# A change to a kernel

A Trainium2 kernel in Tile. Each change is traced through the code before it is run; then its result is given, and at the end why.

## The inputs

From the reference program:

~~~python
D_MODEL = 1024
BATCH = 1
SEQ = 256
DEPTH = 2
N_MIXERS = 4
ALPHA = (2 * DEPTH) ** 0.25
BETA = (8 * DEPTH) ** -0.25
LN_EPS = 1e-5
ML_HEADS = 4
ML_DV = D_MODEL // ML_HEADS
ML_DK = ML_DV // 2
ML_CHUNK = 64
ML_IN = 2 * ML_HEADS * ML_DK + 2 * D_MODEL + 4 * ML_HEADS
GLA_HEADS = 4
GLA_DK = D_MODEL // 2 // GLA_HEADS
GLA_DV = D_MODEL // GLA_HEADS
GLA_RANK = 16
GLA_TAU = 16.0
GLA_CHUNK = 32
GLA_IN = 2 * GLA_HEADS * GLA_DK + 2 * D_MODEL + 2 * GLA_RANK
LRU_WIDTH = D_MODEL
LRU_BLOCKS = 4
LRU_BW = LRU_WIDTH // LRU_BLOCKS
CONV_WIDTH = 4
LRU_C = 8.0
LRU_IN = 2 * LRU_WIDTH
MLA_HEADS = 8
MLA_NOPE = 128
MLA_ROPE = 64
MLA_DV = 128
MLA_Q_RANK = 384
MLA_KV_RANK = 256
MLA_IN = MLA_Q_RANK + MLA_KV_RANK + MLA_ROPE
ROPE_THETA = 10000.0
Q_BLOCK = 128
N_EXPERTS = 16
EXPERT_FF = 1024
CAPACITY_FACTOR = 2
N_MLSTM = (DEPTH - 0 + N_MIXERS - 1) // N_MIXERS
N_GLA = (DEPTH - 1 + N_MIXERS - 1) // N_MIXERS
N_LRU = (DEPTH - 2 + N_MIXERS - 1) // N_MIXERS
HEAD_DIM = 64
def setup_inputs(seed=0):
    out = dict(first_inputs(seed))
    for name, value in second_inputs(seed + 1).items():
        if name != "x":
            out[name + "_2"] = value
    for name, value in third_inputs(seed + 2).items():
        if name != "x":
            out[name + "_3"] = value
    return out
def setup_inputs(seed=0):
    import zlib
    import numpy as np
    out = dict(_drawn_inputs(seed))
    spreads = {}
    factors = {'mlstm_norm_g': 3.41,
     'gla_norm_g': 3.893,
     'l0_norm_g_2': 4.005,
     'l0_nsa_gate_b_2': 5.298,
     'l0_cmp_pe_k_2': 8.0,
     'mem_norm_g_2': 8.0,
     'pool_scale_3': 2.822,
     'c_w_in_3': 5.794,
     'c_w_out_3': 5.714,
     'rel_bias_3': 8.0,
     'final_norm_3': 2.789}
    for name, (base, spread) in spreads.items():
        noise = np.random.default_rng([zlib.crc32(name.encode()), seed]).standard_normal(out[name].shape)
        drawn = base * np.exp(spread * noise) if base else spread * noise
        out[name] = jnp.asarray(drawn.astype(out[name].dtype))
    for name, factor in factors.items():
        out[name] = (out[name] * factor).astype(out[name].dtype)
    return out
~~~

## The kernel

This version passes the check below. Parts that the changes do not touch are left out, as marked.

~~~python
import math
from contextlib import ExitStack
import numpy as np
import concourse.bass as bass
import concourse.tile as tile
from concourse import mybir
from concourse._compat import with_exitstack
import concourse._compat as _compat
def _quiet(msg, *args, **kwargs):
    kwargs.pop("level", None)
_compat.warn_once_per_call_stack = _quiet
_compat.log.warn_once_per_call_stack = _quiet
# ... lines 13 to 21 left out
OP = mybir.AluOpType
AX = mybir.AxisListType
PSUM = bass.MemoryType.PSUM
D = 1024
T = 256
P = 128
NT = 2
# ... lines 29 to 95 left out
class Net:
# ... lines 97 to 106 left out
        self.ps = pool("ps", 8, space=PSUM)
# ... lines 108 to 111 left out
        self.ident = self.const.tile([P, P], F32, name="ident")
# ... lines 113 to 115 left out
        self.identb = self.const.tile([P, P], BF16, name="identb")
# ... lines 117 to 120 left out
        nc.vector.tensor_scalar(self.al, self.ident, ALPHA, None, op0=OP.mult)
# ... lines 122 to 126 left out
        self.raw, self.ready = {}, {}
# ... lines 128 to 169 left out
    def back(self, *gens):
        self.bg.extend(gens)
    def pump(self, n=1):
        for _ in range(n):
            while self.bg:
                try:
                    next(self.bg[0])
                    break
                except StopIteration:
                    self.bg.pop(0)
    def drain(self):
        while self.bg:
            self.pump()
    def bank(self, shape, dt=F32):
        return self.ps.tile(shape, dt, tag="ps", name="ps")
    def dense(self, xT, kt, n, evac):
        nc = self.nc
        xh, xl = xT
        ps = [self.bank([P, 512])[:, :n] for _ in range(NT)]
        k0 = 0
        while k0 < kt:
            m, wh, wl = self.piece(n)
            for k in range(m):
                kk = k0 + k
                for t in range(NT):
                    s = slice(t * P, (t + 1) * P)
                    nc.tensor.matmul(ps[t], xh[:, kk, s], wh[:, k], start=kk == 0, stop=False)
                    nc.tensor.matmul(ps[t], xh[:, kk, s], wl[:, k], start=False, stop=False)
                    nc.tensor.matmul(ps[t], xl[:, kk, s], wh[:, k], start=False, stop=kk == kt - 1)
            k0 += m
            if k0 == kt:
                for t in range(NT):
                    evac(t, ps[t])
            yield
    def dense_T(self, xT, kt, n, evac):
        nc = self.nc
        xh, xl = xT
        nt = n // P
        ps = [self.bank([P, 2, T]) for _ in range(0, nt, 2)]
        k0 = 0
        while k0 < kt:
            m, wh, wl = self.piece(n)
            for k in range(m):
                kk = k0 + k
                for j in range(nt):
                    o, s = ps[j // 2][:, j % 2], slice(j * P, (j + 1) * P)
                    kw = dict(skip_group_check=True)
                    nc.tensor.matmul(o, wh[:, k, s], xh[:, kk], start=kk == 0 and j % 2 == 0, stop=False, **kw)
                    nc.tensor.matmul(o, wh[:, k, s], xl[:, kk], start=False, stop=False, **kw)
                    nc.tensor.matmul(o, wl[:, k, s], xh[:, kk], start=False, stop=kk == kt - 1, **kw)
            k0 += m
            if k0 == kt:
                for j in range(0, nt, 2):
                    evac(j, ps[j // 2][:, :min(2, nt - j)])
            yield
# ... lines 225 to 227 left out
        ps = self.bank([n, T])
        k0 = 0
# ... lines 230 to 240 left out
    def out_begin(self, kt, residual=False):
        nc = self.nc
        ps = [[self.bank([P, 512]) for _ in range(2)] for _ in range(NT)]
        if residual:
            for c in range(2):
                for t in range(NT):
                    nc.tensor.matmul(ps[t][c], self.al, self.x[:, t, c * 512:(c + 1) * 512], start=True, stop=False)
        return dict(kt=kt, ps=ps, k=0, fresh=not residual)
    def out_feed(self, o, yT, nk, by_token=False):
        nc = self.nc
        yh, yl = yT
        n = nk if by_token else 1
        for j in range(0, nk, n):
            ws = []
            for i in range(n):
                m, wh, wl = self.piece(D, o["k"] + i + 1 < o["kt"])
                assert m == 1
                ws.append((wh[:, 0], wl[:, 0]))
            banks = [(t, c) for t in range(NT) for c in range(2)]
            for t, c in banks if by_token else sorted(banks, key=lambda b: b[1]):
                cs, s = slice(c * 512, (c + 1) * 512), slice(t * P, (t + 1) * P)
                for i, (wh, wl) in enumerate(ws):
                    first, last = o["k"] + i == 0 and o["fresh"], o["k"] + i == o["kt"] - 1
                    for w, y, f, l in ((wh, yh, first, False), (wl, yh, False, False), (wh, yl, False, last)):
                        nc.tensor.matmul(o["ps"][t][c], y[:, j + i, s], w[:, cs], start=f, stop=l)
            o["k"] += n
            yield
    def out_end(self, o, by=None):
        nc, x = self.nc, self.x
        for c in range(2):
            for t in range(NT):
                s = slice(c * 512, (c + 1) * 512)
                if by is None:
                    nc.vector.tensor_tensor(x[:, t, s], x[:, t, s], o["ps"][t][c], op=OP.add)
                else:
                    nc.vector.scalar_tensor_tensor(x[:, t, s], o["ps"][t][c], by[:, t:t + 1], x[:, t, s], op0=OP.mult, op1=OP.add)
# ... lines 277 to 280 left out
    def rsqrt(self, v, shape, eps, scale=1.0, pool=None):
# ... lines 282 to 284 left out
        nc.vector.tensor_scalar(s, v, scale, eps, op0=OP.mult, op1=OP.add)
# ... lines 286 to 297 left out
        ps = self.bank([P, T])
# ... lines 299 to 301 left out
    def xT_tiles(self):
        return tuple(self.xtp.tile([P, 8, T], F32R, tag=t, name=t) for t in ("xTh", "xTl"))
    def yT_tiles(self, pool, kt, bufs=2):
        return tuple(pool.tile([P, kt, T], F32R, tag=t, name=t, bufs=bufs) for t in ("yTh", "yTl"))
    def to_T(self, src, w, dst, gain=None, bias=None, raw=None):
# ... lines 307 to 339 left out
        mv = self.sm.tile([P, NT, 2], F32, tag="ln_mv", name="ln_mv")
# ... lines 341 to 366 left out
        nc.scalar.activation(e, e, AF.Exp, scale=-1.0)
        nc.scalar.activation(e, e, AF.Ln, bias=1.0)
# ... lines 369 to 372 left out
    def mlstm(self):
        nc, a, x = self.nc, self.a, self.x
        H, DK, DV = 4, 128, 256
        tri = self.tri
        with self.tc.tile_pool(name="ml", bufs=1) as po, self.tc.tile_pool(name="mlr", bufs=1, side="right") as pr:
# ... lines 378 to 387 left out
            qT = po.tile([P, H, T], F32, name="qT")
            kT = po.tile([P, H, T], F32, name="kT")
            sg = pr.tile([P, NT, D], F32, name="sg")
            hh = pr.tile([P, NT, D], F32, name="hh")
            mv = pr.tile([P, NT, H, 2], F32, name="mv")
            def ev_v(c):
                return lambda t, ps: nc.scalar.activation(v[:, t, 2 * c:2 * c + 2, :DV], ps.rearrange("p (h d) -> p h d", h=2), AF.Copy)
            def ev_o(c):
                s = slice(c * 512, (c + 1) * 512)
                def ev(t, ps):
                    nc.scalar.activation(sg[:, t, s], ps, AF.Sigmoid)
                    nc.gpsimd.tensor_tensor(sg[:, t, s], sg[:, t, s], ng[:, s], op=OP.mult)
# ... lines 400 to 454 left out
            W = [po.tile([P, 2, 384], F32, name=f"W{h}") for h in range(H)]
# ... lines 456 to 502 left out
    def heads_out(self, hh, mv, sg, H, DV):
# ... lines 504 to 506 left out
        full = self.xT_tiles()
        for h in range(H + 1):
            if h < H:
# ... lines 510 to 514 left out
                if h == 0:
                    self.drain()
# ... lines 517 to 521 left out
        self.drain()
        self.sums = op["ps"]
# ... lines 524 to 533 left out
    def gla(self):
        nc, a, x = self.nc, self.a, self.x
        H, DK, DV = 4, 128, 256
        with self.tc.tile_pool(name="gl", bufs=1) as po, self.tc.tile_pool(name="glr", bufs=1, side="right") as pr:
# ... lines 538 to 550 left out
            qT = po.tile([P, H, T], F32, name="qT")
            kT = po.tile([P, H, T], F32, name="kT")
# ... lines 553 to 563 left out
            def ev_v(c):
                return lambda t, ps: nc.scalar.activation(v[:, t, c * 512:(c + 1) * 512], ps, AF.Copy)
            def ev_o(c):
                s = slice(c * 512, (c + 1) * 512)
                def ev(t, ps):
                    nc.scalar.activation(sg[:, t, s], ps, AF.Silu)
                    nc.gpsimd.tensor_tensor(sg[:, t, s], sg[:, t, s], ng[:, s], op=OP.mult)
# ... lines 571 to 596 left out
            mv = pr.tile([P, NT, H, 2], F32, name="mv")
# ... lines 598 to 668 left out
    def moe(self, i, mem=False):
        nc, a, x = self.nc, self.a, self.x
        E, CAP, EX = 16, 32, 7
        with self.tc.tile_pool(name="moex", bufs=1, reuse_waits="tile") as px, \
                self.tc.tile_pool(name="moey", bufs=1, reuse_waits="tile") as py_, \
                self.tc.tile_pool(name="moe", bufs=1, reuse_waits="tile") as po:
# ... lines 675 to 732 left out
            mx = po.tile([P, NT], F32, name="mx")
# ... lines 734 to 831 left out
            def expert_mm(lhs, done):
                ps = [self.bank([P, 512]) for _ in range(2)]
                for _ in range(5):
                    s = next(it)
                    g, name, k0, nk, c0, n = steps[s]
# ... lines 837 to 888 left out
            self.drain()
# ... lines 890 to 917 left out
    def sum_sq(self, src, r2):
        nc = self.nc
        junk = self.bank([P, 512])
        for t in range(NT):
            for c in range(2):
                nc.scalar.activation(junk, src[:, t, c * 512:(c + 1) * 512], AF.Square,
                                     accum_out=r2[:, t, c:c + 1])
# ... lines 925 to 933 left out
    def prep(self):
        with self.tc.tile_pool(name="prep", bufs=1) as p:
            for _ in self.prepare(p):
                pass
    def prepare(self, p):
# ... lines 939 to 975 left out
        src = scr[:, :]
# ... lines 977 to 997 left out
        sums = self.const.tile([P, 2, 2, 16], F32, name="wrs")
# ... lines 999 to 1013 left out
    def mem(self, slot):
# ... lines 1015 to 1017 left out
        def run():
# ... lines 1019 to 1027 left out
            mT = tuple(slot(F32R).rearrange("p (k t) -> p k t", k=8) for _ in range(2))
            self.to_T(m, D, mT, gain=self.gains[:, 8])
            yield
            for k, v in self.mem_kv:
                yield from self.dense_T(mT, 8, 256, lambda j, ps: nc.scalar.activation(k[:, j:j + 2], ps, AF.Copy))
                yield from self.dense(mT, 8, 256, lambda t, ps: nc.vector.tensor_copy(v[:, t], ps))
        self.back(run())
    def pre(self, i, p):
        xT = self.xT_tiles()
        act, dve = self.to_T(self.x, D, xT, gain=self.gains[:, i])
# ... lines 1038 to 1049 stand in the diff
        return R
    def later(self, fn):
        fn()
        yield
# ... lines 1054 to 1104 stand in the diff
            for j in range(nb):
                nc.tensor.transpose(pt[:, j], pr[:, j * P:(j + 1) * P], self.ident)
            pT = p2.tile([P, 4, P], F32, tag="at_pT", name="at_pT", bufs=3)
# ... lines 1108 to 1126 stand in the diff
            if i > 1 and i % 2:
                value(i - 3)
            yield
            if 0 < i <= len(groups):
                turn(i - 1)
    def even_plan(self):
        w = self.a["l0_w_in_2"]
# ... lines 1134 to 1136 left out
    def even(self):
        nc, a = self.nc, self.a
        with self.tc.tile_pool(name="ev", bufs=1) as po, self.tc.tile_pool(name="ev2", bufs=2) as p2:
# ... lines 1140 to 1142 left out
            w1 = po.tile([P, 2560], F32, tag="big", name="w1")[:, :2048].rearrange("p (j l e) -> p j l e", j=2, l=16)
            pe = po.tile([P, 2, P], F32, tag="pe", name="pe")[:16]
            w2 = po.tile([64, 3, 64], F32, name="w2")
            for j, nm in enumerate("kv"):
# ... lines 1147 to 1155 left out
            zT = po.tile([P, 10, T], F32, name="zT")
            _, dve = self.to_T(self.x, D, xT, gain=self.gains[:, 19], bias=self.gains[:, 20],
# ... lines 1158 to 1162 left out
            def rot(dst, ps, t, nh):
                v = ps.rearrange("p (h a d) -> p h a d", a=2, d=32)
                o = dst.rearrange("p (h a d) -> p h a d", a=2, d=32)
                tm = p2.tile([P, 512], F32, tag="rot", name="rot")[:, :nh * 64].rearrange("p (h a d) -> p h a d", a=2, d=32)
                cb = cos[:, t][:, None, None, :].to_broadcast([P, nh, 2, 32])
                sb = sin[:, t][:, None, :].to_broadcast([P, nh, 32])
# ... lines 1169 to 1187 left out
            kdup = po.tile([P, NT, 2, 2, 2, 64], F32, tag="mkT", name="kdup")
            nvs = po.tile([P, NT, P], F32, name="nvs")
            nvw = po.tile([P, NT, P], F32, name="nvw")
            gates = po.tile([P, NT, 24], F32, name="gates")
            def dup(dst, t, ps):
                tmp = p2.tile([P, P], F32, tag="kd", name="kd")
                rot(tmp, ps, t, 2)
                src = tmp.rearrange("p (g d) -> p g d", g=2)
                nc.scalar.activation(dst[:, :, 0], src, AF.Copy)
                nc.gpsimd.tensor_copy(dst[:, :, 1], src)
            def ev1(t, ps):
                rt = r[:, t:t + 1]
                dup(kcvc[:, t, 0], t, ps[:, :128])
                for i in range(2):
                    nc.scalar.activation(kcvc[:, t, 1, :, i], ps[:, 128:256].rearrange("p (g d) -> p g d", g=2), AF.Copy, scale=rt)
                dup(kdup[:, t, 0], t, ps[:, 256:384])
                nc.scalar.activation(nvs[:, t], ps[:, 384:512], AF.Copy, scale=rt)
            def ev2(t, ps):
                dup(kdup[:, t, 1], t, ps[:, :128])
                nc.scalar.activation(nvw[:, t], ps[:, 128:256], AF.Copy, scale=r[:, t:t + 1])
                nc.vector.scalar_tensor_tensor(gates[:, t], ps[:, 256:280], r[:, t:t + 1], gb, op0=OP.mult, op1=OP.add)
            ksT, kwT = (po.tile([P, 2, T], F32, tag=n, name=n) for n in ("ksT", "kwT"))
            nqT, mqT = (po.tile([P, 4, T], F32, name=n) for n in ("nqT", "mqT"))
            def ev_z(k0):
                def ev(j, ps):
                    nc.vector.tensor_tensor(zT[:, k0 + j:k0 + j + 2], ps, R[:, None, :].to_broadcast([P, 2, T]), op=OP.mult)
                return ev
            def ev_e(j, ps):
                if j:
                    ev_z(8)(0, ps)
                else:
                    nc.vector.scalar_tensor_tensor(eqT, ps, 0.125, R[:, None, :].to_broadcast([P, 2, T]), op0=OP.mult, op1=OP.mult)
            nq_, g_nq = rotated()
            mq_, g_mq = rotated()
# ... lines 1222 to 1232 stand in the diff
                for g in range(2):
                    for t in range(NT):
                        nc.tensor.transpose(pt[:, g, t * P:(t + 1) * P], kcvc[:, t, j, g].rearrange("p a d -> p (a d)"), self.ident)
                for i in range(2):
                    s = slice(64 * i, 64 * i + 64)
                    for g in range(2):
                        src = pt[s, g]
                        nc.vector.tensor_copy(bl[s, j, :, g, :15], bass.AP(tensor=src.tensor, offset=src.offset + i,
                                                                            ap=[src.ap[0], [2, 16], [16, 15]]))
            pp = self.bank([P, 2, 16])
            for j in range(2):
                nc.tensor.transpose(pp[:, j], pe[:, j], self.ident[:16, :16])
            nc.vector.tensor_copy(bl[:, :, :, :, 15], pp[:, :, :, None].to_broadcast([P, 2, 16, 2]))
            turned(ksT, lambda t, j: kdup[:, t, 0, j].rearrange("p a d -> p (a d)"))
# ... lines 1247 to 1266 left out
            mv = po.tile([P, NT, 512], F32, tag="mv", name="mv")
            eqT = po.tile([P, 2, T], F32, tag="eq", name="eqT")
            turned(kwT, lambda t, j: kdup[:, t, 1, j].rearrange("p a d -> p (a d)"))
            mkT = po.tile([P, 4, T], F32, tag="mkT", name="mkT")
# ... lines 1271 to 1288 left out
            nsa = [self.bank([P, 4, P]) for _ in range(NT)]
            q_of = lambda h: nqT[64 * (h % 2):64 * (h % 2) + 64, h // 2]
            def compressed():
                ps = self.bank([P, NT, 8, 16])
                for t in range(NT):
                    for h in range(0, 8, 2):
                        nc.tensor.matmul(ps[:, t, h:h + 2], nqT[:, h // 2, t * P:(t + 1) * P], kcT[:, h // 4], start=True, stop=True)
                sc = po.tile([P, NT, 8, 16], F32, name="sc")
                cb = lambda j: cm[:, j][:, :, None, :].to_broadcast([P, NT, 8, 16])
                nc.vector.tensor_tensor(sc, cb(0), ps, op=OP.add)
                mx = po.tile([P, NT, 8], F32, name="cmx")
                nc.vector.tensor_reduce(mx, sc, axis=AX.X, op=OP.max)
                nc.vector.tensor_tensor(sc, sc, mx[:, :, :, None].to_broadcast([P, NT, 8, 16]), op=OP.subtract)
                nc.scalar.activation(sc, sc, AF.Exp)
                nc.vector.tensor_tensor(sc, sc, cb(1), op=OP.mult)
                nc.vector.tensor_reduce(mx, sc, axis=AX.X, op=OP.add)
                nc.vector.tensor_scalar(mx, mx, 1e-30, None, op0=OP.max)
                nc.vector.reciprocal(mx, mx)
                nc.vector.tensor_tensor(mx, mx, gates[:, :, :8], op=OP.mult)
                nc.vector.tensor_tensor(sc, sc, mx[:, :, :, None].to_broadcast([P, NT, 8, 16]), op=OP.mult)
                yield
                pt = self.bank([P, NT, P])
                for t in range(NT):
                    nc.tensor.transpose(pt[:, t], sc[:, t].rearrange("p h n -> p (h n)"), self.ident)
                pcT = po.tile([P, NT, P], F32, tag="pe", name="pcT")
                nc.vector.tensor_copy(pcT, pt)
                yield
                for t in range(NT):
# ... lines 1317 to 1357 stand in the diff
        v = lambda h: (w, 8, 2048 + h * 512, 512)
        o = lambda h, n=4: (wo[h * 512:h * 512 + n * P], n, 0, D)
        self.plan((w, 8, 6144, 512), *((w, 8, c, 512) for c in (0, 1024, 512, 1536)),
                  v(0), z(0), v(1), z(1), o(0), v(2), z(2), o(1), v(3), z(3), o(2), o(4, 2), o(3))
    def odd(self):
        nc, a = self.nc, self.a
        H, DV = 4, 512
        with self.tc.tile_pool(name="od", bufs=1) as po, self.tc.tile_pool(name="od2", bufs=2) as p2:
# ... lines 1366 to 1369 left out
            eqT, ezT = (po.tile([P, 2, T], F32, name=n) for n in ("eqT", "ezT"))
            def ev_e(j, ps):
                nc.scalar.activation(ezT if j else eqT, ps, AF.Copy, scale=1.0 if j else 0.125)
            qk = [po.tile([P, 8, T], F32, tag=f"rqk{i}", name=f"rqk{i}") for i in range(2)]
            cb = cos[:, None, :].to_broadcast([P, 2, T])
            def ev_rot(i, c):
                def ev(j, ps):
                    o = qk[i][:, 4 * c + j:4 * c + j + 2]
                    tm = p2.tile([P, 512], F32, tag="at_p", name="rt").rearrange("p (a t) -> p a t", a=2)
                    nc.vector.tensor_tensor(o, ps, cb, op=OP.mult)
                    nc.vector.tensor_tensor(tm[:, 0], ps[:, 1], sin, op=OP.mult)
                    nc.vector.tensor_tensor(tm[:, 1], ps[:, 0], sin, op=OP.mult)
                    nc.gpsimd.tensor_tensor(o[:, 0], o[:, 0], tm[:, 0], op=OP.subtract)
                    nc.gpsimd.tensor_tensor(o[:, 1], o[:, 1], tm[:, 1], op=OP.add)
# ... lines 1384 to 1386 left out
            W = [po.tile([P, 384], F32, name=f"W{h}") for h in range(H)]
# ... lines 1388 to 1401 left out
            def values(h):
                vv, w = v[h % 2], W[h]
# ... lines 1404 to 1408 left out
                mv = p2.tile([P, NT, 2], F32, tag="mv", name="mv")
# ... lines 1410 to 1416 left out
            def gate(h):
                for t in range(NT):
                    nc.gpsimd.tensor_tensor(ys[h][:, t], ys[h][:, t], sz[h % 2][:, t], op=OP.mult)
            def turn(h):
                yT = self.yT_tiles(p2, 4)
                self.to_T(ys.pop(h), DV, yT)
                return yT
            def done(t, ps):
                s = slice(t * P, (t + 1) * P)
                nc.vector.tensor_tensor(ezT[:, :, s], ezT[:, :, s], ps, op=OP.mult)
            half = lambda tl: (lambda h: tl[64 * (h % 2):64 * (h % 2) + 64, h // 2])
            mk, mv_ = self.mem_kv[1]
            self.back(self.dense_T(xT, 8, 512, ev_e), *(self.dense_T(xT, 8, 512, ev_rot(i, c)) for c in range(2) for i in range(2)))
            self.pump(4)
            R = self.spread(r, po)
            nc.vector.tensor_tensor(cos, self.xpos[0], R, op=OP.mult)
            nc.vector.tensor_tensor(sin, self.xpos[1], R, op=OP.mult)
            for z in (eqT, ezT):
# ... lines 1435 to 1441 stand in the diff
            scores(1)
            self.drain()
            self.back(g_v(0), g_z(0))
            self.pump(2)
            scores(2)
            scores(3)
# ... lines 1448 to 1450 left out
            for h in range(H):
                values(h)
                self.drain()
                gate(h)
                if h < 3:
                    self.back(g_v(h + 1))
                    self.pump(2)
                    yT = turn(h)
                    self.pump(2)
                    self.back(g_z(h + 1))
# ... lines 1461 to 1470 left out
            yT = turn(3)
            self.back(self.out_feed(op, yT, 4))
            self.drain()
            self.out_end(op)
    FF = tuple((c, min(512, 2816 - c)) for c in range(0, 2816, 512))
    def ffn_plan(self, which, layer):
        wg, wu, wd = (self.a[f"ffn{which}_w_{s}_3"][layer] for s in ("gate", "up", "down"))
# ... lines 1478 to 1487 left out
        xT = self.xT_tiles()
# ... lines 1489 to 1504 left out
    def ffn(self, which, layer):
        nc = self.nc
        with self.tc.tile_pool(name="ff", bufs=1) as po, self.tc.tile_pool(name="ff2", bufs=2) as p2:
            first = (which, layer) == (1, 0)
# ... lines 1509 to 1513 left out
            def gate(g):
                def ev(j, ps):
                    v = g[:, j:j + ps.shape[1]]
                    nc.vector.tensor_tensor(v, ps, R[:, None, :].to_broadcast(list(ps.shape)), op=OP.mult)
                    nc.scalar.activation(v, v, AF.Silu)
                return ev
            def up(g, hT):
                def ev(j, ps):
                    s = slice(j, j + ps.shape[1])
                    nc.vector.tensor_tensor(g[:, s], ps, g[:, s], op=OP.mult)
                    nc.scalar.activation(hT[0][:, s], g[:, s], AF.Copy)
                    nc.vector.tensor_tensor(hT[1][:, s], g[:, s], hT[0][:, s], op=OP.subtract)
# ... lines 1526 to 1530 left out
            for i, (c, m) in enumerate(self.FF):
# ... lines 1532 to 1540 left out
                if not i:
                    self.pump(6)
                    R = self.spread(r, po)
                    for fn, j, ps in early:
                        fn(j, ps)
                self.drain()
                next(prep, None)
                if prev:
# ... lines 1549 to 1553 left out
                    self.drain()
# ... lines 1555 to 1569 left out
        po = self.mix_pool.__enter__()
# ... lines 1571 to 1591 left out
    def mix(self):
# ... lines 1593 to 1595 left out
        with self.tc.tile_pool(name="mx", bufs=1) as po, self.tc.tile_pool(name="mx2", bufs=4) as p2:
# ... lines 1597 to 1600 left out
            def ev_gate(c):
                def ev(j, ps):
                    Rb = R[:, None, :].to_broadcast([P, 2, T])
                    s = sg[:, c + j:c + j + 2]
                    nc.vector.tensor_tensor(s, ps, Rb, op=OP.mult)
                    nc.scalar.activation(s, s, AF.Sigmoid)
                    nc.gpsimd.tensor_tensor(s, s, Rb, op=OP.mult)
                    nc.vector.tensor_tensor(z[:, c + j:c + j + 2, 32:], vals.pop(c + j), s, op=OP.mult)
# ... lines 1609 to 1647 left out
            def pool_branch():
# ... lines 1649 to 1655 left out
                for g in range(0, 4, 2):
                    pp = self.bank([P, 2, T])
                    for i in range(2):
                        nc.tensor.matmul(pp[:, i], pw[:, g + i], ypT[:, g + i], start=True, stop=True)
                        sc = cw[:, g + i, 34:35]
# ... lines 1661 to 1663 left out
            def weave(gen, k):
                for i, _ in enumerate(gen):
                    if i % 2 == 1 and i // 2 < k:
                        self.pump(1)
            self.pump(3)
            R = self.spread(r, po)
            self.pump(1)
            yT = self.yT_tiles(po, 8, 1)
# ... lines 1672 to 1692 left out
            self.drain()
# ... lines 1694 to 1700 left out
            self.drain()
# ... lines 1702 to 1707 left out
    def dsa(self):
        nc, a = self.nc, self.a
        with self.tc.tile_pool(name="ds", bufs=1) as po, self.tc.tile_pool(name="ds2", bufs=2) as p2:
# ... lines 1711 to 1713 left out
            bias = po.tile([P, 16, T], F32, name="bias")
            dst = self.t5[:, :]
            nc.gpsimd.dma_start(bias, bass.AP(tensor=dst.tensor, offset=dst.offset + 127,
                                              ap=[[16 * 384 - 1, P], [384, 16], [1, T]]))
            xT, r = self.pre(5, po)
            Rq = po.tile([P, T], F32, name="Rq")
            R = po.tile([P, T], F32, name="R")
            kw = po.tile([72, T], F32, name="kw")
            kiT = po.tile([P, T], F32, name="kiT")
            wi = po.tile([P, NT, 8], F32, name="wi")
            qiT = po.tile([P, 4, T], F32, name="qiT")
            qT = po.tile([P, 8, T], F32, name="qT")
            kT = po.tile([P, 8, T], F32, name="kT")
            v = po.tile([P, NT, D], F32, name="v")
            def ev_T(dst, c, s):
                sb = s[:, None, :].to_broadcast([P, 2, T])
                return lambda j, ps: nc.vector.tensor_tensor(dst[:, c + j:c + j + 2], ps, sb, op=OP.mult)
            def qkv(c):
                return (self.dense_T(xT, 8, 512, ev_T(qT, 4 * c, Rq)), self.dense_T(xT, 8, 512, ev_T(kT, 4 * c, R)),
                        self.dense(xT, 8, 512, lambda t, ps: nc.scalar.activation(v[:, t, c * 512:(c + 1) * 512], ps, AF.Copy,
                                                                                  scale=r[:, t:t + 1])))
            self.back(self.dense_S(xT, 8, 72, lambda ps: nc.scalar.activation(kw, ps, AF.Copy)), self.dense_T(xT, 8, 512, ev_T(qiT, 0, R)), *qkv(0), *qkv(1))
            self.pump(4)
            nc.scalar.activation(R, self.spread(r, po), AF.Copy)
            nc.vector.tensor_scalar(Rq, R, 0.125, None, op0=OP.mult)
            self.pump(1)
            pk = self.bank([P, T])
            for i in (0, 64):
                nc.tensor.matmul(pk[i:i + 64], self.ident[:64, :64], kw[:64], start=True, stop=True, tile_position=(0, i))
            nc.vector.tensor_tensor(kiT, pk, R, op=OP.mult)
            pw = self.bank([P, NT, 8])
            for t in range(NT):
                nc.tensor.transpose(pw[:, t], kw[64:, t * P:(t + 1) * P], self.ident[64:72, 64:72])
                nc.vector.tensor_scalar(wi[:, t], pw[:, t], r[:, t:t + 1], 512 ** -0.5, op0=OP.mult, op1=OP.mult)
            self.pump(1)
            mask = po.tile([P, NT, T], BF16, name="mask")
            def indexer():
                sc = []
                for t in range(NT):
                    wd = P * (t + 1)
                    per = 512 // wd
                    sc.append([po.tile([P, T], F32, name=f"sc{t}{j}")[:, :wd] for j in range(2)])
                    s0 = sc[t][0]
                    first = True
                    for b in range(0, 4, per):
# ... lines 1759 to 1763 left out
                        for p in range(2):
                            rl = p2.tile([P, 512], F32, tag="rl", name="rl")[:, :per * wd].rearrange("p (a n) -> p a n", a=per)
                            nc.scalar.activation(rl, pr[p], AF.Relu)
                            for i in range(per):
                                wc = wi[:, t, 2 * (b + i) + p:2 * (b + i) + p + 1]
                                if first:
                                    nc.vector.tensor_scalar(s0, rl[:, i], wc, None, op0=OP.mult)
                                    first = False
# ... lines 1772 to 1774 left out
                    nc.vector.tensor_tensor(s0, s0, neg256[:, T - wd:], op=OP.add)
                for i in range(8):
                    for t in range(NT):
                        top = p2.tile([P, 8], F32, tag="top", name="top")
                        nc.vector.max(out=top, in_=sc[t][i % 2])
                        nc.vector.match_replace(out=sc[t][1 - i % 2], in_to_replace=top, in_values=sc[t][i % 2], imm_value=-3.0e38)
                    yield
                for t in range(NT):
                    wd = P * (t + 1)
                    s0 = sc[t][0]
                    nc.vector.tensor_scalar(s0, s0, -2.0e38, NEG, op0=OP.is_gt, op1=OP.mult)
                    nc.vector.tensor_tensor(mask[:, t, T - wd:], s0, neg256[:, T - wd:], op=OP.min)
# ... lines 1787 to 1812 stand in the diff
        xg = self.xT_tiles()[0].bitcast(F32).rearrange("p a b -> p (a b)").rearrange("p (t d) -> p t d", t=NT)
        junk = self.bank([P, 512])
        for t in range(NT):
            s2 = self.sm.tile([P, NT, 2], F32, tag="s2", name="s2")[:, 0]
            for c in range(2):
                s = slice(c * 512, (c + 1) * 512)
                nc.vector.scalar_tensor_tensor(x[:, t, s], ps[t][c], by[:, t:t + 1], x[:, t, s], op0=OP.mult, op1=OP.add)
                nc.scalar.activation(junk, x[:, t, s], AF.Square, accum_out=s2[:, c:c + 1])
# ... lines 1821 to 1824 left out
            for c in range(2):
                s = slice(c * 512, (c + 1) * 512)
                if c or not t:
                    nc.scalar.activation(xg[:, t, s], xg[:, t, s], AF.Copy, scale=r)
# ... lines 1829 to 1871 left out
~~~

## The check

Each version is built for the chip and then run in the instruction-level simulator with its race detector on. The run must end, and the outputs must be finite and agree with the reference within bounds. A version can fail by a data race, a semaphore race, a deadlock, NaN or inf, wrong values, a read of memory that it has not written, or a refusal by the build. The simulator fills memory that was never written with NaN and refuses most reads of bytes that still belong to an earlier tile. Tile gives a tile its slot at its first write; tiles of one tag take their slots in the order in which the code first writes them, while other ready work may be reordered; a deadlock over slots is found when the kernel is built.

## Change 1, to the kernel above

~~~diff
--- before.py
+++ after.py
@@ -1038,12 +1038,16 @@
         self.front = dve[-1:]
         with self.tc.issue_after(act.ins):
             return xT, self.rstd(self.x, p)
-    def spread(self, r, p, scratch=None):
+    def diag(self, r, p, w=T, **kw):
+        dg = p.tile([P, w], F32, name="diag", **kw)[:, :T].rearrange("p (t n) -> p t n", t=NT)
+        for t in range(NT):
+            self.nc.vector.tensor_scalar(dg[:, t], self.ident, r[:, t:t + 1], None, op0=OP.mult)
+        return dg
+    def spread(self, r, p, dg=None):
         nc = self.nc
-        dg = p.tile([P, NT, P], F32, name="diag") if scratch is None else scratch
+        dg = dg or self.diag(r, p)
         pr = self.bank([P, NT, P])
         for t in range(NT):
-            nc.vector.tensor_scalar(dg[:, t], self.ident, r[:, t:t + 1], None, op0=OP.mult)
             nc.tensor.matmul(pr[:, t], self.tri[:, 2], dg[:, t], start=True, stop=True)
         R = p.tile([P, T], F32, name="spread")
         nc.vector.tensor_copy(R, pr.rearrange("p t n -> p (t n)"))
@@ -1054,51 +1058,53 @@
     def weave(self, gen, n=1):
         for _ in gen:
             self.pump(n)
-    def attend(self, p2, n, q_of, k_of, v_of, done=None, causal=True, mask=None, bias=None, gate=None, out=None):
+    def job(self, n, q_of, k_of, v_of, done=None, causal=True, mask=None, bias=None, gate=None, out=None,
+            ready=None):
+        return {k: v for k, v in locals().items() if k != "self"}
+    def attend(self, p2, *jobs):
         nc = self.nc
         groups = []
-        for t in range(NT):
-            wd = P * (t + 1) if causal else T
-            per = 512 // wd
-            for b in range(0, n // 2, per):
-                for par in range(2):
-                    groups.append((t, wd, [par + 2 * i for i in range(b, min(b + per, n // 2))]))
-        sums = [p2.tile([P, 8], F32, tag="at_sum", name="at_sum", bufs=4) for _ in range(NT)]
-        mx = [p2.tile([P, 8], F32, tag="at_mx", name="at_mx", bufs=4) for _ in range(NT)]
+        for jb in jobs:
+            for t in range(NT):
+                wd = P * (t + 1) if jb["causal"] else T
+                per, n = 512 // wd, jb["n"] // 2
+                for b in range(0, n, per):
+                    for par in range(2):
+                        groups.append((jb, t, wd, [par + 2 * i for i in range(b, min(b + per, n))]))
         kw = dict(skip_group_check=True)
-        prob, probT = {}, {}
-        sums_of, fresh = dict(enumerate(out or ())), {}
+        prob, probT, sums_of = {}, {}, {}
         def scores(i):
-            t, wd, hs = groups[i]
+            jb, t, wd, hs = groups[i]
             m = len(hs)
+            if jb["ready"]:
+                jb["ready"]("k")
             ps = self.bank([P, m, wd])
             for j, h in enumerate(hs):
-                nc.tensor.matmul(ps[:, j], q_of(h)[:, t * P:(t + 1) * P], k_of(h)[:, :wd], start=j == 0, stop=False, **kw)
-            if mask is not None:
-                nc.tensor.matmul(ps, self.identb, mask(t)[:, None, :].to_broadcast([P, m, wd]), start=False, stop=True, **kw)
-            elif causal:
+                nc.tensor.matmul(ps[:, j], jb["q_of"](h)[:, t * P:(t + 1) * P], jb["k_of"](h)[:, :wd], start=j == 0, stop=False, **kw)
+            if jb["mask"] is not None:
+                nc.tensor.matmul(ps, self.identb, jb["mask"](t)[:, None, :].to_broadcast([P, m, wd]), start=False, stop=True, **kw)
+            elif jb["causal"]:
                 nc.tensor.matmul(ps[:, :, wd - P:], self.identb, self.negb[:, 1][:, None, :].to_broadcast([P, m, P]),
                                  start=False, stop=True, **kw)
             pr = p2.tile([P, 512], F32, tag="at_p", name="at_p")
-            hc = slice(hs[0], hs[-1] + 1, 2)
-            if bias is None:
-                nc.vector.tensor_reduce(mx[t][:, hc], ps, axis=AX.X, op=OP.max, negate=True)
+            mx, rc = (p2.tile([P, 4], F32, tag=n, name=n, bufs=4)[:, :m] for n in ("at_mx", "at_sum"))
+            if jb["bias"] is None:
+                nc.vector.tensor_reduce(mx, ps, axis=AX.X, op=OP.max, negate=True)
             for j, h in enumerate(hs):
                 o, src, sc = pr[:, j * wd:(j + 1) * wd], ps[:, j], 1.0
-                if bias is not None:
-                    nc.vector.tensor_tensor_reduce(out=o, in0=ps[:, j], in1=bias(h, t, wd), scale=-1.0, scalar=3.0e38,
-                                                   op0=OP.add, op1=OP.min, accum_out=mx[t][:, h:h + 1])
+                if jb["bias"] is not None:
+                    nc.vector.tensor_tensor_reduce(out=o, in0=ps[:, j], in1=jb["bias"](h, t, wd), scale=-1.0, scalar=3.0e38,
+                                                   op0=OP.add, op1=OP.min, accum_out=mx[:, j:j + 1])
                     src, sc = o, -1.0
-                nc.scalar.activation(o, src, AF.Exp, scale=sc, bias=mx[t][:, h:h + 1], accum_out=sums[t][:, h:h + 1])
-            rc = sums[t][:, hc]
+                nc.scalar.activation(o, src, AF.Exp, scale=sc, bias=mx[:, j:j + 1], accum_out=rc[:, j:j + 1])
             nc.vector.reciprocal(rc, rc)
-            if gate is not None:
-                nc.vector.tensor_tensor(rc, rc, gate(t)[:, hc], op=OP.mult)
+            if jb["gate"] is not None:
+                nc.vector.tensor_tensor(rc, rc, jb["gate"](t)[:, hs[0]:hs[-1] + 1:2], op=OP.mult)
             pv = pr[:, :m * wd].rearrange("p (m w) -> p m w", m=m)
             nc.vector.tensor_tensor(pv, pv, rc[:, :, None].to_broadcast([P, m, wd]), op=OP.mult)
             prob[i] = pr
         def turn(i):
-            t, wd, hs = groups[i]
+            _, t, wd, hs = groups[i]
             nb = len(hs) * wd // P
             pr = prob.pop(i)
             pt = self.bank([P, nb, P])
@@ -1108,19 +1114,23 @@
             nc.vector.tensor_copy(pT[:, :nb], pt)
             probT[i] = pT
         def value(i):
-            t, wd, hs = groups[i]
-            first = t not in sums_of
-            if first:
-                sums_of[t] = self.bank([P, n // 2, P])
+            jb, t, wd, hs = groups[i]
+            key = id(jb), t
+            if jb["ready"]:
+                jb["ready"]("v")
+            first = jb["out"] is None and key not in sums_of
+            if key not in sums_of:
+                sums_of[key] = self.bank([P, jb["n"] // 2, P]) if first else jb["out"][t]
+            acc = sums_of[key]
             ns = wd // P
             for j in range(len(hs)):
                 for s in range(ns):
                     for par in range(2):
                         h = hs[j] + par
-                        nc.tensor.matmul(sums_of[t][64 * par:64 * par + 64, h // 2], v_of(h, s), probT[i + par][:, j * ns + s],
+                        nc.tensor.matmul(acc[64 * par:64 * par + 64, h // 2], jb["v_of"](h, s), probT[i + par][:, j * ns + s],
                                          start=first and j == s == 0, stop=False, tile_position=(0, 64 * par), **kw)
-            if done and (i + 2 == len(groups) or groups[i + 2][0] != t):
-                done(t, sums_of[t])
+            if jb["done"] and (i + 2 == len(groups) or groups[i + 2][:2] != (jb, t)):
+                jb["done"](t, acc)
         for i in range(len(groups) + 2):
             if i < len(groups):
                 scores(i)
@@ -1222,11 +1232,12 @@
             self.back(self.dense(xT, 8, 512, ev1), g_nq, self.dense(xT, 8, 280, ev2), g_mq)
             self.pump(2)
             r = self.rstd(self.x, po)
+            dg = self.diag(r, p2, w=512, tag="at_p")
             for t in range(NT):
                 for o, s in ((cos, self.rope[0]), (sin, self.rope[1])):
                     nc.vector.tensor_scalar(o[:, t], s[:, t], r[:, t:t + 1], None, op0=OP.mult)
             self.pump(6)
-            R = self.spread(r, po, p2.tile([P, 512], F32, tag="rot", name="dg")[:, :T].rearrange("p (t n) -> p t n", t=NT))
+            R = self.spread(r, po, dg)
             bl = po.tile([P, 2, 16, 2, 16], F32, tag="mv", name="bl")
             for j in range(2):
                 pt = self.bank([P, 2, T])
@@ -1317,41 +1328,44 @@
                     for k in range(4):
                         nc.tensor.matmul(nsa[t][:, k], vcb[:, 2 * k:2 * k + 2].rearrange("p h d -> p (h d)"), pcT[:, t],
                                          start=k == 0, stop=False, skip_group_check=True)
-            self.weave(compressed())
-            for br, (kT, vv) in enumerate(((ksT, nvs), (kwT, nvw))):
-                self.weave(self.attend(p2, 8, q_of, lambda h, kT=kT: kT[64 * (h % 2):64 * (h % 2) + 64, h // 4],
-                                       lambda h, s, vv=vv: vv[:, s, 64 * (h // 4):64 * (h // 4) + 64],
-                                       gate=lambda t, br=br: gates[:, t, 8 + 8 * br:16 + 8 * br], out=nsa))
-            self.drain()
-            full = self.xT_tiles()
-            y = po.tile([P, 2560], F32, tag="big", name="y").rearrange("p (k t) -> p k t", t=T)
-            op = self.out_begin(10)
+            half = lambda tl: (lambda h: tl[64 * (h % 2):64 * (h % 2) + 64, h // 2])
+            fed = {}
             def gated(k0, m):
                 def done(t, ps):
-                    s = slice(t * P, (t + 1) * P)
+                    if not fed:
+                        self.drain()
+                        fed.update(xT=self.xT_tiles(), op=self.out_begin(10),
+                                   y=po.tile([P, 2560], F32, tag="big", name="y").rearrange("p (k t) -> p k t", t=T))
+                        nc.scalar.activation(zT, zT, AF.Silu)
+                    s, y = slice(t * P, (t + 1) * P), fed["y"]
                     nc.vector.tensor_tensor(y[:, k0:k0 + m, s], zT[:, k0:k0 + m, s], ps, op=OP.mult)
+                    if t == NT - 1:
+                        h, l = (q[:, k0 % 8:k0 % 8 + m] for q in fed["xT"])
+                        for j in range(0, m, 2):
+                            s, d = y[:, k0 + j:k0 + j + 2], slice(j, j + 2)
+                            nc.scalar.activation(h[:, d], s, AF.Copy)
+                            nc.vector.tensor_tensor(l[:, d], s, h[:, d], op=OP.subtract)
+                        self.back(self.out_feed(fed["op"], (h, l), m))
                 return done
-            def feed(k0, m):
-                h, l = (q[:, k0 % 8:k0 % 8 + m] for q in full)
-                for j in range(0, m, 2):
-                    s, d = y[:, k0 + j:k0 + j + 2], slice(j, j + 2)
-                    nc.scalar.activation(h[:, d], s, AF.Copy)
-                    nc.vector.tensor_tensor(l[:, d], s, h[:, d], op=OP.subtract)
-                self.back(self.out_feed(op, (h, l), m))
-            nc.scalar.activation(zT[:, :4], zT[:, :4], AF.Silu)
-            nc.scalar.activation(zT[:, 4:], zT[:, 4:], AF.Silu)
-            for t in range(NT):
-                gated(0, 4)(t, nsa[t])
-            feed(0, 4)
-            half = lambda tl: (lambda h: tl[64 * (h % 2):64 * (h % 2) + 64, h // 2])
-            self.weave(self.attend(p2, 8, half(mqT), half(mkT), lambda h, s: mv[:, s, 64 * h:64 * h + 64], gated(4, 4)))
-            feed(4, 4)
+            def nsa_done(t, ps):
+                if t:
+                    for i in range(NT):
+                        gated(0, 4)(i, nsa[i])
+            jobs = [self.job(8, q_of, lambda h, kT=kT: kT[64 * (h % 2):64 * (h % 2) + 64, h // 4],
+                             lambda h, s, vv=vv: vv[:, s, 64 * (h // 4):64 * (h // 4) + 64],
+                             done=nsa_done if br else None,
+                             gate=lambda t, br=br: gates[:, t, 8 + 8 * br:16 + 8 * br], out=nsa)
+                    for br, (kT, vv) in enumerate(((ksT, nvs), (kwT, nvw)))]
             mk, mv_ = self.mem_kv[0]
-            self.weave(self.attend(p2, 4, half(eqT), half(mk), lambda h, s: mv_[:, s, 64 * h:64 * h + 64], gated(8, 2), causal=False))
+            jobs += [self.job(8, half(mqT), half(mkT), lambda h, s: mv[:, s, 64 * h:64 * h + 64], gated(4, 4)),
+                     self.job(4, half(eqT), half(mk), lambda h, s: mv_[:, s, 64 * h:64 * h + 64], gated(8, 2), causal=False)]
+            att, comp = self.attend(p2, *jobs), compressed()
+            for g in (comp, att, comp, att, comp):
+                next(g, None)
+                self.pump()
+            self.weave(att)
             self.drain()
-            feed(8, 2)
-            self.drain()
-            self.out_end(op)
+            self.out_end(fed["op"])
     def odd_plan(self):
         w, wo = self.a["l1_w_in_2"], self.a["l1_w_out_2"]
         z = lambda h: (w, 8, 4096 + h * 512, 512)
@@ -1435,7 +1449,7 @@
                 nc.vector.tensor_tensor(z, z, R[:, None, :].to_broadcast([P, 2, T]), op=OP.mult)
             nc.scalar.activation(ezT, ezT, AF.Silu)
             self.pump(3)
-            self.weave(self.attend(p2, 4, half(eqT), half(mk), lambda h, s: mv_[:, s, 64 * h:64 * h + 64], done, causal=False))
+            self.weave(self.attend(p2, self.job(4, half(eqT), half(mk), lambda h, s: mv_[:, s, 64 * h:64 * h + 64], done, causal=False)))
             self.pump(1)
             scores(0)
             self.pump(1)
@@ -1725,13 +1739,28 @@
             qT = po.tile([P, 8, T], F32, name="qT")
             kT = po.tile([P, 8, T], F32, name="kT")
             v = po.tile([P, NT, D], F32, name="v")
-            def ev_T(dst, c, s):
+            there = set()
+            def ev_T(dst, c, s, name=None):
                 sb = s[:, None, :].to_broadcast([P, 2, T])
-                return lambda j, ps: nc.vector.tensor_tensor(dst[:, c + j:c + j + 2], ps, sb, op=OP.mult)
+                def ev(j, ps):
+                    nc.vector.tensor_tensor(dst[:, c + j:c + j + 2], ps, sb, op=OP.mult)
+                    if j:
+                        there.add(name)
+                return ev
+            def ev_v(c):
+                def ev(t, ps):
+                    nc.scalar.activation(v[:, t, c * 512:(c + 1) * 512], ps, AF.Copy, scale=r[:, t:t + 1])
+                    if t:
+                        there.add(("v", c))
+                return ev
+            def ready(c):
+                def wait(name):
+                    while (name, c) not in there:
+                        self.pump()
+                return wait
             def qkv(c):
-                return (self.dense_T(xT, 8, 512, ev_T(qT, 4 * c, Rq)), self.dense_T(xT, 8, 512, ev_T(kT, 4 * c, R)),
-                        self.dense(xT, 8, 512, lambda t, ps: nc.scalar.activation(v[:, t, c * 512:(c + 1) * 512], ps, AF.Copy,
-                                                                                  scale=r[:, t:t + 1])))
+                return (self.dense_T(xT, 8, 512, ev_T(qT, 4 * c, Rq)), self.dense_T(xT, 8, 512, ev_T(kT, 4 * c, R, ("k", c))),
+                        self.dense(xT, 8, 512, ev_v(c)))
             self.back(self.dense_S(xT, 8, 72, lambda ps: nc.scalar.activation(kw, ps, AF.Copy)), self.dense_T(xT, 8, 512, ev_T(qiT, 0, R)), *qkv(0), *qkv(1))
             self.pump(4)
             nc.scalar.activation(R, self.spread(r, po), AF.Copy)
@@ -1787,26 +1816,26 @@
             self.weave(indexer())
             half = lambda tl: (lambda h: tl[64 * (h % 2):64 * (h % 2) + 64, h // 2])
             def att(c):
-                h, l = yT[c]
                 def done(t, ps):
+                    if c and not t:
+                        yT.append(tuple(q[:, 4:] for q in self.xT_tiles()))
+                    h, l = yT[c]
                     s = slice(t * P, (t + 1) * P)
                     nc.scalar.activation(h[:, :, s], ps, AF.Copy)
                     nc.vector.tensor_tensor(l[:, :, s], ps, h[:, :, s], op=OP.subtract)
+                    if t == NT - 1:
+                        if not c:
+                            self.drain()
+                            fed.append(self.out_begin(8))
+                        self.back(self.out_feed(fed[0], yT[c], 4))
                 q, k = half(qT[:, 4 * c:4 * c + 4]), half(kT[:, 4 * c:4 * c + 4])
-                return self.attend(p2, 8, q, k, lambda h, s: v[:, s, c * 512 + 64 * h:c * 512 + 64 * h + 64], done,
+                return self.job(8, q, k, lambda h, s: v[:, s, c * 512 + 64 * h:c * 512 + 64 * h + 64], done,
                                    mask=lambda t: mask[:, t, T - P * (t + 1):],
-                                   bias=lambda h, t, wd: bias[:, 8 * c + h, T - wd:])
-            yT = [self.yT_tiles(po, 4, 1)]
-            self.weave(att(0))
+                                   bias=lambda h, t, wd: bias[:, 8 * c + h, T - wd:], ready=ready(c))
+            yT, fed = [self.yT_tiles(po, 4, 1)], []
+            self.weave(self.attend(p2, att(0), att(1)))
             self.drain()
-            yT.append(tuple(q[:, 4:] for q in self.xT_tiles()))
-            op = self.out_begin(8)
-            self.back(self.out_feed(op, yT[0], 4))
-            self.weave(att(1))
-            self.drain()
-            self.back(self.out_feed(op, yT[1], 4))
-            self.drain()
-            self.out_end(op)
+            self.out_end(fed[0])
     def final(self, ps, by):
         nc, x = self.nc, self.x
         g = self.bcast(self.a["final_norm_3"], D)
~~~

### Trace

1. The diff in order.
 - `spread`: the `diag` build is split out. `diag` makes [P,w] and views the first 256 columns as [P,2,128].
 - `job`/`attend`: a list of jobs runs through one pipeline. `at_mx`/`at_sum` become one [P,4] tile per group, 4 bufs, and sums are keyed by `(id(jb), t)`.
 - `value`: `ready`, `out` and `done` are taken per job.
 - `even`: `dg` sits in tag `at_p`. Four jobs run in one `attend`, with `compressed` interleaved, and `fed` is filled inside `done`.
 - `odd`: wraps its one job.
 - `dsa`: the `there`/`ready` flags; both halves run in one `attend`, with the drain and `out_begin` inside `done`.

2. `diag`/`spread`. `dg[:, t]` is written on VectorE from `ident` and `r`, both fp32 SBUF, before the matmul `pr[:, t]` reads it. Default callers get [P,256], the bytes of the old [P,NT,P]. In `even` the tile is [P,512] in `at_p`, the shape `scores` uses. It holds one slot from `diag` to `spread`; printed evacuations pumped meanwhile use `rot` and `kd`, so `pump(6)` has no printed need of that slot. `dg or self.diag` takes the given view when one is passed.

3. `job` returns its arguments through `locals()`, less `self`, evaluated in the function's own scope, so every key `attend` reads exists. `groups[i + 2][:2] != (jb, t)` compares dicts: the same job matches by identity, and different jobs stop at a differing `n` or at differing lambdas (`q_of` or `k_of`) before any access pattern is compared.

4. Group counts. Eight causal heads: t=0 has wd=128, per=4, 2 groups; t=1 has wd=256, per=2, 4 groups; 6 in all. The four-head job has wd=256, per=2, so 2+2. `even` has 6+6+6+4=22, `dsa` 12, `odd` 4. All are even, so the pair `value(i-3)` never straddles jobs. `even` ends with i=23, `value(20)`, covering groups 20 and 21. `probT[i-3]` and `probT[i-2]` were turned at iterations i-2 and i-1. Three `at_pT` slots suffice.

5. Per-group statistics. m is at most 4, so `[:, :m]` of [P,4] fits. The reduce or the accumulating op writes each `mx` column before Exp reads it as bias, and Exp writes `rc` before the reciprocal. The gate slice has stride 2 and m columns. Tile supplies the waits that the Trainium skill's VectorE page says a same-engine read-after-write needs.

6. `nsa` accumulation. Does `value` add before the starting matmul? `compressed` has two yields, so its third `next` issues `start=k == 0`. In `(comp, att, comp, att, comp)` att has run only i=0 and i=1 by then. `value(0)` comes at i=3. With `out` set, `first` is False and nothing clears the bank later. The skill's PSUM page says a starting matmul clears bits for the bank's written quadrants; here it comes once per bank and first, so the partial sums survive.

7. New sums banks. For `out=None`, `start` is set at j=s=0 for par 0 and par 1. They write partitions 0-63 and 64-127, different quadrants, so neither clears the other. Later columns find clear bits and overwrite.

8. `even`, job 1's end. `value(10)` runs at i=13 and calls `nsa_done(1)`; `gated` drains, takes new `xT_tiles`, begins four output banks and applies Silu to `zT`. But `scores(12)` and `scores(13)` already read `mqT` and `mkT`. Are these written without the old drain? `g_mq` was queued before `pump(2)` and `pump(6)`; `mkT`'s producers lie in the left-out lines before `nsa`. Between `compressed` and `scores(12)` there are 5 pumps in the interleave and 10 in the weave, 15 in all. If a 512-column piece holds two k tiles, a projection takes 4 pumps, so about three projections pass. Whether `mkT` is among them depends on the unprinted queue order. `mv` is first read by `value(12)` at i=15, after the drain; `eqT` by `scores(18)`. Those two close.

9. Reuse of `fed["xT"]` columns. k0=8 writes columns 0:2, which feed 0 read, and the drain before it is gone. Feed 0 is queued at i=13 on an empty list and has four yields: pumps at i=13 to 16 emit it all. Feed 4 is queued at `value(16)`, i=19, and pumps at 19 to 22 emit it. Columns 0:2 are rewritten at i=23. Every old read is already in program order, so Tile orders write after read. Weight pieces are consumed in the order 4, 4, 2 as before, all after the drain.

10. PSUM slots, eight. Before i=13: `nsa` 2, a background projection 2, scores and transpose 1 to 2 each. At i=13 `gated` reads both `nsa` banks before the pump first writes the outputs. After it: output 4, one sums bank, perhaps a second while the first is read, scores 1, transpose 1: at most 8. Score banks are freed by VectorE/ScalarE work that needs no later matmul; `at_p` of group i-2 is read by `turn(i-2)` at iteration i-1. No cycle appears.

11. Reentry: could `drain` or `pump` call a running generator? `attend` is iterated by `weave` (in `even` also by direct `next` calls), never placed in `bg`, so `next(self.bg[0])` never meets it.

12. `dsa` flags. `ev_T` adds `("k", c)` at j=2, the last evacuation of four chunks; `ev_v` adds `("v", c)` at t=1. `wait` looks up `(name, c)`, the same tuples, so the loop ends. `qT` of each half is queued before its `kT`, so the key flag implies the query. `scores(6)` pumps until `kT` half 1 exists, before its own bank is written.

13. `dsa` outputs. `value(4)` at i=7 finishes half 0, drains the remaining projections, begins four banks and queues feed 0. `value(6)` at i=9 takes `xT_tiles` for half 1, after all old `xT` readers were emitted. Half 1's feed is queued at the end and drained before `out_end(fed[0])`. Counts 4+4 equal `out_begin(8)`.

14. `odd`: one job of four groups, `done` at `value(0)` and `value(2)`; pump count is unchanged, six yields.

15. Weighing. Slots, column reuse, start flags and `dsa` readiness close on printed lines. The riskiest new access is `scores(12)` reading `mkT`; 15 pumps stand ahead of it, but its producers' order is not printed. No printed line leaves it unwritten, so a pass is forecast, with a read of unwritten memory as the remaining danger.

Verdict before the run: it passes the check (chance of passing: 70 in 100).

### Result

The version passed the check.

## Why change 1 passed

A near version read memory that it had not written, or went out of bounds:

~~~text
RuntimeError: Attempt to read data for sbuf tensor kT_16866 (id: 2082) accessed memory that's potentially conflicting with
  - ypT_12553 (line 1681, id: 1616)
~~~

From that version to this one (the hunks that bear on the fault; one other is left out):

~~~diff
--- before.py
+++ after.py
@@ -1059,5 +1059,6 @@
         for _ in gen:
             self.pump(n)
-    def job(self, n, q_of, k_of, v_of, done=None, causal=True, mask=None, bias=None, gate=None, out=None):
+    def job(self, n, q_of, k_of, v_of, done=None, causal=True, mask=None, bias=None, gate=None, out=None,
+            ready=None):
         return {k: v for k, v in locals().items() if k != "self"}
     def attend(self, p2, *jobs):
@@ -1076,4 +1077,6 @@
             jb, t, wd, hs = groups[i]
             m = len(hs)
+            if jb["ready"]:
+                jb["ready"]("k")
             ps = self.bank([P, m, wd])
             for j, h in enumerate(hs):
@@ -1735,11 +1740,26 @@
             kT = po.tile([P, 8, T], F32, name="kT")
             v = po.tile([P, NT, D], F32, name="v")
-            def ev_T(dst, c, s):
+            there = set()
+            def ev_T(dst, c, s, name=None):
                 sb = s[:, None, :].to_broadcast([P, 2, T])
-                return lambda j, ps: nc.vector.tensor_tensor(dst[:, c + j:c + j + 2], ps, sb, op=OP.mult)
+                def ev(j, ps):
+                    nc.vector.tensor_tensor(dst[:, c + j:c + j + 2], ps, sb, op=OP.mult)
+                    if j:
+                        there.add(name)
+                return ev
+            def ev_v(c):
+                def ev(t, ps):
+                    nc.scalar.activation(v[:, t, c * 512:(c + 1) * 512], ps, AF.Copy, scale=r[:, t:t + 1])
+                    if t:
+                        there.add(("v", c))
+                return ev
+            def ready(c):
+                def wait(name):
+                    while (name, c) not in there:
+                        self.pump()
+                return wait
             def qkv(c):
-                return (self.dense_T(xT, 8, 512, ev_T(qT, 4 * c, Rq)), self.dense_T(xT, 8, 512, ev_T(kT, 4 * c, R)),
-                        self.dense(xT, 8, 512, lambda t, ps: nc.scalar.activation(v[:, t, c * 512:(c + 1) * 512], ps, AF.Copy,
-                                                                                  scale=r[:, t:t + 1])))
+                return (self.dense_T(xT, 8, 512, ev_T(qT, 4 * c, Rq)), self.dense_T(xT, 8, 512, ev_T(kT, 4 * c, R, ("k", c))),
+                        self.dense(xT, 8, 512, ev_v(c)))
             self.back(self.dense_S(xT, 8, 72, lambda ps: nc.scalar.activation(kw, ps, AF.Copy)), self.dense_T(xT, 8, 512, ev_T(qiT, 0, R)), *qkv(0), *qkv(1))
             self.pump(4)
@@ -1812,5 +1832,5 @@
                 return self.job(8, q, k, lambda h, s: v[:, s, c * 512 + 64 * h:c * 512 + 64 * h + 64], done,
                                    mask=lambda t: mask[:, t, T - P * (t + 1):],
-                                   bias=lambda h, t, wd: bias[:, 8 * c + h, T - wd:])
+                                   bias=lambda h, t, wd: bias[:, 8 * c + h, T - wd:], ready=ready(c))
             yT, fed = [self.yT_tiles(po, 4, 1)], []
             self.weave(self.attend(p2, att(0), att(1)))
~~~

The easiest place to break is `dsa`. Half 1 is now in the same `attend` as half 0, so the `self.drain()` that used to stand between `self.weave(att(0))` and `self.weave(att(1))` no longer comes before half 1's scores. Half 0's `done` now holds the drain and runs in `value(4)` at i=7. `scores(6)` at i=6 and `scores(7)` at i=7 come before it.

In the passing version `scores` first calls `jb["ready"]("k")`. This pumps until `("k", 1)` is in `there`, and `ev_T` adds that name only after its j=2 evacuation, the second of two, which takes the last two of four chunks. The half-1 query projection is queued ahead of the key projection, so it is emitted too.

The near version lacked these lines and stopped on a read of `kT_16866` whose bytes still conflicted with `ypT_12553`. The message does not name the reading instruction or the half. Half 0's keys are read after the same pumps as in the kernel above, which passed, so the pair that fits is a half-1 score matmul, traced before the evacuation into `kT[:, 4:8]`, against the old tile from `mix`. The deciding rule comes from the stated check and the message: a read traced before the tile's write finds another tile's bytes. Tile takes its dependencies from the code's order, so it cannot order that read after a write that comes later in the code.

On a chip. No chip run of this version is shown, and a pass in the simulator leaves that open.

The trace in hindsight. The forecast was right, and step 12 decided it: `scores(6)` pumps until `kT` half 1 exists. Recounted: 12 groups in `dsa`, `value(4)` at i=7, `value(6)` at i=9; in `even` 22 groups and 15 pumps before `scores(12)`. Step 8 left open whether `mkT` is written by then, and its "two k tiles" per piece is an assumption on left-out lines; the pass settles that read for this simulator only, and the build settles that the slots of step 10 do not deadlock, not its count of banks. Step 15 ranked `mkT` as the riskiest access, yet the near run broke at `kT`, which step 12 had closed.

To carry over. When two stages are merged into one pipeline, find each drain that used to separate them and check that the later stage's first read is traced after its producer's last evacuation, for instance by an explicit readiness wait as in `dsa` or by enough pumps ahead of it, and not by a drain that runs a few iterations later.
